# A change to a kernel

A Trainium2 kernel in raw Bass. Each change is traced through the code before it is run; then its result is given, and at the end why.

## The inputs

From the reference program:

~~~python
D_MODEL = 2048
BATCH = 1
SEQ = 256
DEPTH = 1
HEAD_DIM = 128
ROPE_THETA = 10000.0
Q_BLOCK = 128
LN_EPS = 1e-5
DEEPNORM_ALPHA = (2 * DEPTH) ** 0.25
DEEPNORM_BETA = (8 * DEPTH) ** -0.25
FFN_HIDDEN = 256 * ((8 * D_MODEL // 3 + 255) // 256)
NSA_HEADS = 8
NSA_KV_GROUPS = 2
NSA_HPG = NSA_HEADS // NSA_KV_GROUPS
CMP_BLOCK = 32
CMP_STRIDE = 16
CMP_HIDDEN = 2 * HEAD_DIM
SEL_BLOCK = 64
SEL_TOPK = 16
WIN = 512
DIL_PATTERNS = ((128, 1), (512, 4), (2048, 16))
N_DIL = len(DIL_PATTERNS)
DIL_HPG = 4
DIL_HEADS = N_DIL * DIL_HPG
NSA_Q_W = NSA_HEADS * HEAD_DIM
NSA_KV_W = NSA_KV_GROUPS * HEAD_DIM
NSA_GATE_W = NSA_HEADS * 3
DIL_W = DIL_HEADS * HEAD_DIM
IN_SIZES = (NSA_Q_W, NSA_KV_W, NSA_KV_W, NSA_KV_W, NSA_KV_W, NSA_KV_W, NSA_KV_W, NSA_GATE_W,
            DIL_W, DIL_W, DIL_W, D_MODEL, D_MODEL)
IN_WIDTH = sum(IN_SIZES)
BRANCH_A_W = NSA_HEADS * HEAD_DIM
BRANCH_B_W = DIL_HPG * HEAD_DIM
kernel_name = "hybrid_nsa_dilated_macaron_deepnorm"
~~~

The reference program's inputs, by name, type and shape:

~~~text
x: float32 [1, 256, 2048]
ffn1_w_gate: float32 [1, 2048, 5632]
ffn1_w_up: float32 [1, 2048, 5632]
ffn1_w_down: float32 [1, 5632, 2048]
ln_ffn1_g: float32 [1, 2048]
ln_ffn1_b: float32 [1, 2048]
w_in: float32 [1, 2048, 11288]
cmp_k_pos: float32 [1, 32, 128]
cmp_k_w1: float32 [1, 4096, 256]
cmp_k_w2: float32 [1, 256, 128]
cmp_v_pos: float32 [1, 32, 128]
cmp_v_w1: float32 [1, 4096, 256]
cmp_v_w2: float32 [1, 256, 128]
w_branch_a: float32 [1, 1024, 2048]
w_branch_b: float32 [1, 512, 2048]
w_o: float32 [1, 2048, 2048]
ln_mix_g: float32 [1, 2048]
ln_mix_b: float32 [1, 2048]
ffn2_w_gate: float32 [1, 2048, 5632]
ffn2_w_up: float32 [1, 2048, 5632]
ffn2_w_down: float32 [1, 5632, 2048]
ln_ffn2_g: float32 [1, 2048]
ln_ffn2_b: float32 [1, 2048]
~~~

## The kernel

This version passes the check below. Parts that the changes do not touch are left out, as marked.

~~~python
from contextlib import ExitStack
import numpy as np
import concourse.bass as bass
from concourse import mybir
F32 = mybir.dt.float32
F32R = mybir.dt.float32r
ALU = mybir.AluOpType
ACT = mybir.ActivationFunctionType
AX_X = mybir.AxisListType.X
P = 128
D = 2048
TOKENS = 256
TILES = TOKENS // P
HEAD = 128
HIDDEN = 5632
COLS = 512
KT = D // P
FT = HIDDEN // P
RING = 4
SLOT_KT = 2
SLOT = SLOT_KT * COLS
LAG = 2
BANKS = 4
OUT_PIECES = ((0, 1024), (1024, 1536), (1536, D))
# ... lines 25 to 30 stand in the diff
ALPHA = 2.0 ** 0.25
EPS = 1e-5
FFN_UNIT = 4.0
UNIT = (FFN_UNIT, 1.0, FFN_UNIT)
SCALE = HEAD ** -0.5
MASKED = -1e30
GU_CHUNKS = HIDDEN // COLS
GU_SLOTS = KT // SLOT_KT
DOWN_SLOTS = FT // SLOT_KT
OUT_CHUNKS = D // COLS
GROUPS = 2
HPG = 4
NSA_HEADS = GROUPS * HPG
CMP_BLOCK, CMP_STRIDE = 32, 16
N_CMP = (TOKENS - CMP_BLOCK) // CMP_STRIDE + 1
CMP_HIDDEN = 2 * HEAD
CMP_SLOTS = CMP_BLOCK // 4
N_BLK = GROUPS * N_CMP
WIDE = 66
PATTERNS = ((128, 1), (512, 4), (2048, 16))
NSA_GATES = NSA_HEADS * 3
W_GATE0 = 2560
GELU_C = (2.0 / np.pi) ** 0.5
DIL0 = W_GATE0 + NSA_GATES
MIX_ORDER = [("kv", 1024), ("kv", 1536), ("kv", 2048), ("q", 0), ("q", 512)]
for _p in range(3):
    MIX_ORDER += [("q", DIL0 + _p * 512), ("k", DIL0 + 1536 + _p * 512), ("v", DIL0 + 3072 + _p * 512)]
MIX_ORDER += [("gate", DIL0 + 4608 + _n * 512) for _n in range(8)]
CHUNK_BUF = [0, 1, 2, 3, 4, 5, 6, 7, 8, 9, 10, 11, 12, 13, 0, 1, 2, 5, 6, 7, 3, 4]
SPREAD_FROM, SPREAD = 4, 4
MIX_SEQ = [(_o, _s) for _o in range(SPREAD_FROM) for _s in range(8)]
for _n in range(4 * SPREAD):
    MIX_SEQ += [(SPREAD_FROM + _n // 4, 2 * _n % 8), (SPREAD_FROM + _n // 4, 2 * _n % 8 + 1), (("cmp", _n // 8), _n % 8)]
MIX_SEQ += [(_o, _s) for _o in range(SPREAD_FROM + SPREAD, len(MIX_ORDER)) for _s in range(8)]
MIX_SLOTS = len(MIX_SEQ)
CHUNK_END = {_o: _n for _n, (_o, _s) in enumerate(MIX_SEQ) if _s == 7}
ENDED = {_n: _o for _o, _n in CHUNK_END.items() if _o in range(len(MIX_ORDER))}
CMP_END = [CHUNK_END[("cmp", _v)] for _v in range(2)]
CMP_BANK = BANKS - 1
SLC, WINDOW, CMP, DIL = range(4)
Z_PIECES = ((0, 512), (512, 1024), (1024, 2048))
PIECES = 2 * SPLIT + KT // SLOT_KT - SPLIT
UNITS = [(SLC, 0, 44), (WINDOW, 0, 0), (SLC, 1, 0), (WINDOW, 1, 0), (CMP, 0, 0), (CMP, 1, 0),
         (DIL, 0, 86), (DIL, 1, 106), (DIL, 2, 131)]
CLASSES = 4
def by_class(u):
    kind, g, _ = UNITS[u]
    return kind == DIL and PATTERNS[g][1] % CLASSES == 0
def n_blocks(u):
    return 2 if UNITS[u][0] == CMP or by_class(u) else 3
class Plan:
    def __init__(self):
# ... lines 83 to 87 left out
def plan():
# ... lines 89 to 94 left out
    def ffn(f):
        for j in range(GU_SLOTS):
# ... lines 97 to 103 left out
    for j in range(GU_SLOTS):
# ... lines 105 to 189 left out
def build(nc, x, w1_gate, w1_up, w1_down, ln1_g, ln1_b, w_in, ck_pos, ck_w1, ck_w2, cv_pos, cv_w1, cv_w2,
          w_a, w_b, w_o, ln2_g, ln2_b, w2_gate, w2_up, w2_down, ln3_g, ln3_b, rope_c, masks_c, small_c, out):
    (w1_gate, w1_up, w1_down, ln1_g, ln1_b, w_in, ck_pos, ck_w1, ck_w2, cv_pos, cv_w1, cv_w2, w_a, w_b, w_o,
     ln2_g, ln2_b, w2_gate, w2_up, w2_down, ln3_g, ln3_b) = (
        a[0] for a in (w1_gate, w1_up, w1_down, ln1_g, ln1_b, w_in, ck_pos, ck_w1, ck_w2, cv_pos, cv_w1, cv_w2,
# ... lines 195 to 198 left out
    with ctx:
        def sb(name, shape, dt=F32, stack=ctx):
            return stack.enter_context(nc.sbuf_tensor(name, shape, dt))
        def sem(name):
            return ctx.enter_context(nc.semaphore(name))
# ... lines 204 to 213 left out
        raw = sb("raw", [P, RING, SLOT])
        w_hi = sb("w_hi", [P, RING, SLOT], F32R)
        w_lo = sb("w_lo", [P, RING, SLOT], F32R)
# ... lines 217 to 233 left out
        gate_t = sb("gate_t", [P, TILES, COLS], F32, over)
        hid = sb("hid", [P, TILES, COLS], F32, over)
        over.close()
        chunks_lo = sb("chunks_lo", [P, 8, TILES, COLS])
# ... lines 238 to 246 left out
        chunks_hi = sb("chunks_hi", [P, 6, TILES, COLS])
        rot_q = sb("rot_q", [P, TILES, COLS])
        rot_k = sb("rot_k", [P, TILES, COLS])
        rot_tmp = sb("rot_tmp", [P, TILES, COLS])
# ... lines 251 to 285 left out
        by_token = [nc.dram_tensor(f"by_token{v}", [TOKENS, COLS], F32, kind="Internal").ap() for v in range(3)]
# ... lines 287 to 291 left out
        raw_loaded = [sem(f"raw_loaded{r}") for r in range(RING)]
        hi_done = sem("hi_done")
        lo_done = sem("lo_done")
        slots_used = sem("slots_used")
        acc_emptied = [sem("acc_emptied0"), sem("acc_emptied1")]
        bank_filled = sem("bank_filled")
        bank_emptied = [sem(f"bank_emptied{b}") for b in range(BANKS)]
        hi_moved = sem("hi_moved")
        x_loaded = [sem(f"x_loaded{q}") for q in range(len(X_PARTS))]
        small_loaded = sem("small_loaded")
        consts_loaded = sem("consts_loaded")
        mix_consts_loaded = sem("mix_consts_loaded")
        cw2_loaded = sem("cw2_loaded")
        ln_nat_loaded = sem("ln_nat_loaded")
        resid_ready = sem("resid_ready")
        gate_tanh = sem("gate_tanh")
        var_ready = sem("var_ready")
        var_biased = sem("var_biased")
        std_ready = sem("std_ready")
        norm_ready = sem("norm_ready")
        first_half_affine = sem("first_half_affine")
        z_dve = sem("z_dve")
        z_act = sem("z_act")
        lo_pairs = sem("lo_pairs")
        stats_done = sem("stats_done")
        roped = sem("roped")
        blk_ready = sem("blk_ready")
        blk_rounded = sem("blk_rounded")
        blk_split = sem("blk_split")
        gelu_in = sem("gelu_in")
        gelu_tanh = sem("gelu_tanh")
        gelu_out = sem("gelu_out")
        folds_ready = sem("folds_ready")
        pads_zeroed = sem("pads_zeroed")
        wg_rounded = sem("wg_rounded")
        wg_split = sem("wg_split")
        max_ready = sem("max_ready")
        probs_ready = sem("probs_ready")
        o_ready = sem("o_ready")
        dil_shift = sem("dil_shift")
        v_saved = [sem("v_saved0"), sem("v_saved1")]
        v_by_class = [sem("v_by_class0"), sem("v_by_class1")]
        o_saved = sem("o_saved")
        o_by_class = sem("o_by_class")
        dil_exp = sem("dil_exp")
        ob_ready = sem("ob_ready")
        merged = sem("merged")
        dve_step = sem("dve_step")
        pool_step = sem("pool_step")
        out_ready = sem("out_ready")
        stored = sem("stored")
        tile0_full = sem("tile0_full")
        tile0_summed = sem("tile0_summed")
        zeros_ready = sem("zeros_ready")
        half_loaded = sem("half_loaded")
        half_rounded = sem("half_rounded")
        table_loaded = sem("table_loaded")
        gu_slot = [0, 0]
        down_slot = [GU_CHUNKS * 2 * GU_SLOTS, 0]
        mix_slot = down_slot[0] + OUT_CHUNKS * DOWN_SLOTS
        tail_slot = mix_slot + MIX_SLOTS
        TAIL_SLOTS = OUT_CHUNKS * 6 + OUT_CHUNKS * GU_SLOTS
        gu_slot[1] = tail_slot + TAIL_SLOTS
        down_slot[1] = gu_slot[1] + GU_CHUNKS * 2 * GU_SLOTS
        ahead = [0, SPLIT]
        gu_acc = [0, 0]
        down_acc = [2 * GU_CHUNKS, 0]
        mix_acc = down_acc[0] + OUT_CHUNKS
        ab_acc = mix_acc + len(MIX_ORDER)
        o_acc = ab_acc + 2 * OUT_CHUNKS
        gu_acc[1] = o_acc + OUT_CHUNKS
        down_acc[1] = gu_acc[1] + 2 * GU_CHUNKS
        assert all(v % 4 == 0 for v in (*gu_slot, *down_slot, mix_slot, tail_slot))
        assert all(v % 2 == 0 for v in (*gu_acc, *down_acc, mix_acc, ab_acc, o_acc))
        def ring_turn(n0, i, per, s):
            return i * (per // RING) + (n0 + s) // RING + 1
        def load_slot(sp, src, n0, i, per, s):
            if not (isinstance(i, int) and n0 + i * per + s < RING):
                sp.wait_ge(lo_done, i * per + (n0 + s - RING + 1))
            r = (n0 + s) % RING
            dst = raw[:, r, :].rearrange("p (t n) -> p t n", n=src.shape[2])
            sp.dma_start(dst, src).then_inc(raw_loaded[r], 16)
        spare = {mix_slot: (act_hi, act_lo, KT // 2), gu_slot[1]: (oT_hi, oT_lo, 0)}
        LAST_SPARE = OUT_CHUNKS * DOWN_SLOTS - RING
        def weights(n0, s):
            if n0 in spare and s < SPARE:
                t, kt = spare[n0][s], spare[n0][2]
                return [t[:, kt + 4 * v:kt + 4 * v + 4, :].rearrange("p k n -> p (k n)") for v in range(2)]
            if n0 == down_slot[1] and s >= LAST_SPARE:
                e = s - LAST_SPARE
                t, kt = (act_hi, act_lo)[e // 2], e % 2 * (KT // 2)
                return [t[:, kt + 4 * v:kt + 4 * v + 4, :].rearrange("p k n -> p (k n)") for v in range(2)]
            r = (n0 + s - (SPARE if mix_slot <= n0 < gu_slot[1] else 2 * SPARE if n0 >= gu_slot[1] else 0)) % RING
            return w_hi[:, r, :], w_lo[:, r, :]
        def round_slot(act, n0, i, per, s):
            r = (n0 + s) % RING
            act.wait_ge(raw_loaded[r], ring_turn(n0, i, per, s) * 16)
            if n0 in spare and isinstance(i, int) and i == 0 and s < SPARE:
                act.wait_ge(slots_used, down_slot[0] if n0 == mix_slot else tail_slot + 6 * OUT_CHUNKS)
            elif n0 == down_slot[1] and s >= LAST_SPARE:
                act.wait_ge(slots_used, down_slot[1])
            elif n0 in spare and isinstance(i, int) and i == 0 and s < SPARE + RING:
                act.wait_ge(slots_used, n0 + s - RING + 1 - SPARE)
            elif not (isinstance(i, int) and n0 + i * per + s < RING):
                act.wait_ge(slots_used, i * per + (n0 + s - RING + 1))
            nc.scalar.activation(weights(n0, s if isinstance(i, int) and i == 0 else s + per)[0], raw[:, r, :],
                                 ACT.Copy).then_inc(hi_done, 1)
        def split_slot(dve, n0, i, per, s):
            r = (n0 + s) % RING
            hi, lo = weights(n0, s if isinstance(i, int) and i == 0 else s + per)
            dve.wait_ge(hi_done, i * per + (n0 + s + 1))
            nc.vector.tensor_tensor(lo, raw[:, r, :], hi.bitcast(F32), ALU.subtract).then_inc(lo_done, 1)
        def multiply_slot(pe, a_hi, a_lo, kt0, pair, first, last, n0, i, per, s, tiles=range(TILES)):
            b_hi, b_lo = weights(n0, s if isinstance(i, int) and i == 0 else s + per)
            outs = [(k, tile) for k in range(SLOT_KT) for tile in tiles]
            pe.wait_ge(hi_done, i * per + (n0 + s + 1))
            for k, tile in outs:
                o, at = acc[:, 2 * pair + tile, :], slice(tile * P, (tile + 1) * P)
                hi = b_hi[:, k * COLS:(k + 1) * COLS]
# ... lines 411 to 413 left out
            for k, tile in outs:
                o, at = acc[:, 2 * pair + tile, :], slice(tile * P, (tile + 1) * P)
                lo = b_lo[:, k * COLS:(k + 1) * COLS]
# ... lines 417 to 461 left out
        def round_pair(act, name, dst, scale=1.0):
            t = T[name]
            wait_filled(act, t)
            if name[0] == "oT" and name[1] >= 4:
                for d, v in zip(in_token_order(name, dst), by_class_in_bank(name)):
                    ins = nc.scalar.activation(d, v, ACT.Copy)
                ins.then_inc(hi_moved, 1)
                return
            nc.scalar.activation(dst, bank[:, t.bank, :], ACT.Copy, scale=scale).then_inc(hi_moved, 1)
# ... lines 471 to 488 left out
        w_gu = [(w1_gate, w1_up), (w2_gate, w2_up)]
        w_dn = [w1_down, w2_down]
        def rows(w):
            return w.rearrange("(t p) n -> p t n", p=P)
        def bank_use(name, i):
            return i + T[name].use
        mix_src = []
        for order, s in MIX_SEQ:
            if order not in range(len(MIX_ORDER)):
                w = (ck_w1, cv_w1)[order[1]]
                mix_src.append(rows(w)[:, 4 * s:4 * s + 4, :])
            else:
                col = MIX_ORDER[order][1]
                mix_src.append(rows(w_in)[:, 2 * s:2 * s + 2, col:col + COLS])
        for n in range(OUT_CHUNKS):
            for w, ns in ((w_a, 4), (w_b, 2)):
                mix_src += [rows(w)[:, 2 * s:2 * s + 2, n * COLS:(n + 1) * COLS] for s in range(ns)]
        for n in range(OUT_CHUNKS):
            mix_src += [rows(w_o)[:, 2 * s:2 * s + 2, n * COLS:(n + 1) * COLS] for s in range(8)]
        assert len(mix_src) == MIX_SLOTS + TAIL_SLOTS
        merge_at = {6 * n + 5 + 3: n for n in range(OUT_CHUNKS)}
        def gate_chunk(act, order):
            wait_acc_full(act, mix_slot + CHUNK_END[order] + 1)
            b = CHUNK_BUF[order]
            last = ("pv", 3, 1) if b < 3 else ("pv", 6, 1) if b >= 5 else ("qT", 5, 1)
            wait_filled(act, T[last])
            nc.scalar.activation(chunk_buf(order), acc_pair(mix_acc + order), ACT.Tanh, scale=0.5) \
                .then_inc(acc_emptied[(mix_acc + order) % 2], 1)
        def move_heads(act, name, t):
            u = name[1]
            wait_filled(act, t)
            src = bank[:, t.bank, :].rearrange("p (h n) -> p h n", n=P)
            dst = qT if name[0] == "qT" else kT
            if by_class(u):
                src = src.rearrange("p h (a r) -> p h a r", r=CLASSES)
                dst = dst.rearrange("p h (r t a) -> p t h a r", r=CLASSES, t=TILES)[:, name[2]]
            else:
                dst = dst[:, :, name[2] * P:(name[2] + 1) * P]
            nc.scalar.activation(dst, src, ACT.Copy).then_inc(bank_emptied[t.bank], 1)
        n_exps = [1 if kind == CMP else 2 * HPG for kind, _, _ in UNITS]
        exps_before = [sum(n_exps[:u]) for u in range(len(UNITS) + 1)]
        def exponentials(act, u, heads):
            kind = UNITS[u][0]
            if kind == CMP and heads.start:
                return
            act.wait_ge(max_ready, u + 1)
            if kind == CMP:
                v = s0[:, 0, 0:8 * N_CMP]
                nc.scalar.activation(v, v, ACT.Exp, scale=SCALE).then_inc(probs_ready, 1)
                return
            for e in heads:
                v = s0[:, e] if e < HPG else s1[:, e - HPG, 0:P] if by_class(u) else s1[:, e - HPG]
                nc.scalar.activation(v, v, ACT.Exp, bias=negmax[:, u, e:e + 1], scale=SCALE,
                                     accum_out=sums[:, u, e:e + 1]).then_inc(probs_ready, 1)
        block = ctx.enter_context(nc.Block())
        @block.sync
        def _(sp):
            def load_x(q):
# ... lines 547 to 556 stand in the diff
            def gu_chunk(f, i):
                for h in range(2):
# ... lines 559 to 566 stand in the diff
                            for q in ((1,), (2,), (), (3, 4))[s] if s < 4 else ():
                                load_x(q)
                            if s == 4:
                                load_vectors()
            def load_vectors():
                for v, a in enumerate((ln1_g, ln1_b, ln2_g, ln2_b)):
                    sp.dma_start(vec_rows[16 * v:16 * v + 16, :], a.rearrange("(t p) -> t p", p=P)) \
                        .then_inc(consts_loaded, 16)
                sp.dma_start(pos_rows[:, 0, :], ck_pos).then_inc(consts_loaded, 16)
                sp.dma_start(pos_rows[:, 1, :], cv_pos).then_inc(consts_loaded, 16)
            def ffn(f):
                gu_chunk(f, 0)
                if f == 0:
                    load_ln(0)
                with sp.Fori(1, GU_CHUNKS) as i:
                    gu_chunk(f, i)
                if f == 1:
                    sp.wait_ge(resid_ready, 2)
                    load_ln(2)
                with sp.Fori(0, 2) as i:
                    for c in range(2):
                        for s in range(DOWN_SLOTS):
                            src = rows(w_dn[f])[:, 2 * s:2 * s + 2, bass.ds(i * (2 * COLS) + c * COLS, COLS)]
                            load_slot(sp, src, down_slot[f], i, 2 * DOWN_SLOTS, c * DOWN_SLOTS + s)
            def load_ln(which):
                g, b = ((ln1_g, ln1_b), (ln2_g, ln2_b), (ln3_g, ln3_b))[which]
                for v, a in enumerate((g, b)):
                    sp.dma_start(ln_nat[:, v, :], a.rearrange("(a n) -> a n", a=1).broadcast_to([P, D])) \
                        .then_inc(ln_nat_loaded, 16)
            ffn(0)
            for pos in range(MIX_SLOTS + TAIL_SLOTS):
                load_slot(sp, mix_src[pos], mix_slot, 0, 0, pos)
                if pos == 4:
                    sp.wait_ge(slots_used, mix_slot)
                    sp.dma_start(rope[:, :, :, :], rope_c).then_inc(mix_consts_loaded, 16)
                    sp.dma_start(masks[:, :, :], masks_c).then_inc(mix_consts_loaded, 16)
                    sp.dma_start(small[:, 0:n_small], small_c[:, 0:n_small]).then_inc(mix_consts_loaded, 16)
                    sp.dma_start(wg_raw.rearrange("p (t n) -> p t n", n=NSA_GATES),
                                 rows(w_in)[:, :, W_GATE0:W_GATE0 + NSA_GATES]) \
                        .then_inc(mix_consts_loaded, 16)
                if pos == 32:
                    sp.wait_ge(resid_ready, 1)
                    for v, w in enumerate((ck_w2, cv_w2)):
                        sp.dma_start(cw2[:, v, :, :], w.rearrange("(t p) n -> p t n", p=P)) \
                            .then_inc(cw2_loaded, 16)
                for u in (7, 8):
                    g = UNITS[u][1]
                    c = mix_acc + 7 + 3 * g
                    if pos == CHUNK_END[7 + 3 * g] + LAG + RING + 2:
                        sp.wait_ge(acc_emptied[c % 2], c // 2 + 1)
                        sp.dma_start(by_token[g].rearrange("(t p) n -> p t n", p=P), chunk_buf(7 + 3 * g)) \
                            .then_inc(v_saved[g - 1], 16)
                    if pos == pl.at[("qT", u, 1)] + LAG + RING + 2:
                        wait_moved(sp, T[("qT", u, 1)])
                        sp.wait_ge(v_saved[g - 1], 16)
                        for r in range(2):
                            sp.dma_start(chunk_buf(5 + 3 * g)[64 * r:64 * r + 64], class_rows(by_token[g], r)) \
                                .then_inc(v_by_class[g - 1], 16)
                if pos == pl.at[("pv", 6, 1)] + LAG + RING + 1:
                    for tile in range(TILES):
                        wait_moved(sp, T[("pv", 6, tile)])
                    sp.wait_ge(probs_ready, exps_before[7])
                    sp.wait_ge(o_ready, 8)
                    sp.dma_start(by_token[0].rearrange("(t p) n -> p t n", p=P), o_dil[0]).then_inc(o_saved, 16)
                    for t, rows_ in zip(stats_by_token, (negmax, sums)):
                        sp.dma_start(t.rearrange("(t p) n -> p t n", p=P), rows_[:, 6].rearrange("p (t n) -> p t n", t=TILES)) \
                            .then_inc(o_saved, 16)
                if pos == pl.at[("pv", 6, 1)] + LAG + RING + 4:
                    sp.wait_ge(o_saved, 48)
                    for r in range(2):
                        half = slice(64 * r, 64 * r + 64)
                        sp.dma_start(o_b[half], class_rows(by_token[0], r)).then_inc(o_by_class, 16)
                        for t, rows_ in zip(stats_by_token, (negmax, sums)):
                            sp.dma_start(rows_[half, len(UNITS)].rearrange("p (t n) -> p t n", t=TILES), class_rows(t, r)) \
                                .then_inc(o_by_class, 16)
                if pos == MIX_SLOTS + 8:
                    wait_filled(sp, T[("oT", 5)])
                    load_ln(1)
            ffn(1)
            out_t = out[0].rearrange("(t p) d -> p t d", p=P)
            for n in range(TILES * len(OUT_PIECES)):
                tile, (lo, hi) = n // len(OUT_PIECES), OUT_PIECES[n % len(OUT_PIECES)]
                sp.wait_ge(out_ready, n + 1)
                sp.dma_start(out_t[:, tile, lo:hi], resid[:, tile, lo:hi]).then_inc(stored, 16)
            sp.wait_ge(stored, 16 * TILES * len(OUT_PIECES))
        @block.scalar
        def _(act):
            def gu_chunk(f, i, peel):
                per, c0 = 2 * GU_SLOTS, gu_acc[f]
# ... lines 656 to 663 stand in the diff
                        x_pairs(s)
                    if peel and f == 1 and SPLIT <= s < GU_SLOTS:
                        x_piece(1, s + SPLIT)
                    if s == GU_SLOTS - 1 + LAG:
                        act.wait_ge(slots_used, i * per + (gu_slot[f] + GU_SLOTS))
                        if not (peel and f == 0):
                            act.wait_ge(acc_emptied[1], i + (c0 // 2))
# ... lines 671 to 681 stand in the diff
                dst = hT_hi[:, bass.ds(i * 4 + (2 * half - 4), 2), :] if not isinstance(i, int) else \
                    hT_hi[:, i * 4 + 2 * half - 4:i * 4 + 2 * half - 2, :]
                nc.scalar.activation(dst, bank[:, half, :].rearrange("p (k n) -> p k n", k=2), ACT.Copy).then_inc(hi_moved, 1)
            def x_pairs(j):
                round_pair(act, ("x", 0, j), pair_of(act_hi, 2 * j))
            def x_piece(f, p):
                ln = 1 if f == 1 else 0
                t, kt, src, mid, tok = norm_piece(f, p)
                wait_filled(act, t)
                if p == 2 * SPLIT:
                    act.wait_ge(slots_used, (gu_slot[1] if ln else mix_slot) + SPARE)
                if ln or p >= 2:
                    act.wait_ge(lo_pairs, PIECES * ln + max(p - 1, 0))
                n = src.shape[1] // 2
                for k in range(2):
                    at = 32 * ln + kt + k
                    ins = nc.scalar.activation(mid[:, k], src[:, k * n:(k + 1) * n],
                                               ACT.Identity, bias=vecT[:, at + 16:at + 17], scale=vecT[:, at:at + 1])
                if p < 2 * SPLIT and p % 2 == 0:
                    ins.then_inc(first_half_affine, 1)
                    act.wait_ge(first_half_affine, SPLIT * ln + p // 2 + 1)
                else:
                    ins.then_inc(bank_emptied[t.bank], 1)
                    wait_moved(act, t)
                nc.scalar.activation(act_hi[:, kt:kt + 2, tok], mid, ACT.Copy).then_inc(hi_moved, 1)
            def down(f):
                for s in range(OUT_CHUNKS * DOWN_SLOTS):
                    round_slot(act, down_slot[f], 0, 0, s)
                    if s in (5, 6):
                        round_h(f, GU_CHUNKS, s - 5)
            def deviation(which, tile):
                act.wait_ge(var_ready, 2 * which + tile + 1)
                nc.scalar.activation(ln_s[:, 5, tile:tile + 1], mv[:, tile, 1:2], ACT.Sqrt,
                                     bias=ln_s[:, 6, which % 2:which % 2 + 1]).then_inc(std_ready, 1)
            def layer_norm_act(which):
                f, n0 = ("mix", 1)[which], (mix_slot, gu_slot[1])[which]
                for s in range(SPARE):
                    round_slot(act, n0, 0, 0, s)
                deviation(which, 0)
                round_slot(act, n0, 0, 0, 2)
                x_piece(f, 0)
                x_piece(f, 1)
                x_piece(f, 2)
                deviation(which, 1)
                x_piece(f, 3)
                round_slot(act, n0, 0, 0, 3)
                x_piece(f, 4)
                x_piece(f, 5)
                x_piece(f, 6)
                x_piece(f, 7)
            act.wait_ge(zeros_ready, 3)
# ... lines 733 to 741 left out
            for pos in range(MIX_SLOTS):
                if pos >= SPLIT:
                    round_slot(act, mix_slot, 0, 0, pos)
                if SPLIT <= pos < GU_SLOTS:
                    x_piece("mix", pos + SPLIT)
                if pos == 17:
                    act.wait_ge(mix_consts_loaded, 64)
                    nc.scalar.activation(wg_hi, wg_raw.rearrange("p (t n) -> p t n", n=NSA_GATES), ACT.Copy) \
                        .then_inc(wg_rounded, 1)
                if pos in (24, 30):
                    v = (pos - 24) // 6
                    act.wait_ge(blk_ready, v + 1)
                    nc.scalar.activation(blk_hi[v], blk[:, :, :, :].rearrange("p j g n -> p j (g n)"), ACT.Copy) \
# ... lines 755 to 761 left out
                for name in pl.by_pos.get(pos - LAG, ()):
                    t = T[name]
                    if name[0] in ("kcT", "vcT"):
                        wait_filled(act, t)
                        nc.scalar.activation(kcvcT[:, int(name[0] == "vcT")].rearrange("p g n -> p (g n)"),
                                             bank[:, t.bank, :], ACT.Copy).then_inc(bank_emptied[t.bank], 1)
                    elif name[0] == "gates":
                        wait_filled(act, t)
                        nc.scalar.activation(gate_sum, bank[0:2 * NSA_GATES, t.bank, 0:TOKENS], ACT.Copy) \
# ... lines 771 to 774 left out
                                             .rearrange("p (t n) -> p t n", t=TILES), ACT.Tanh, scale=0.5) \
                            .then_inc(bank_emptied[t.bank], 1)
                    elif name[0] == "kcmp":
                        wait_filled(act, t)
                        nc.scalar.activation(kcmpT[:, :], bank[:, t.bank, 0:GROUPS * N_CMP], ACT.Copy, scale=0.5) \
                            .then_inc(bank_emptied[t.bank], 1)
                    elif name[0] == "vcmp":
                        wait_filled(act, t)
                        nc.scalar.activation(vcmp[:, :, :], bank[0:N_CMP, t.bank, 0:GROUPS * HEAD]
                                             .rearrange("p (g n) -> p g n", g=GROUPS), ACT.Copy, scale=0.5) \
                            .then_inc(bank_emptied[t.bank], 1)
                    elif name[0] in ("qT", "kT"):
                        move_heads(act, name, t)
                    elif name[0] == "pv" and UNITS[name[1]][0] == DIL:
                        wait_filled(act, t)
                        p_ = UNITS[name[1]][1]
                        act.wait_ge(resid_ready, 1)
                        nc.scalar.activation(o_dil[p_][:, name[2], :], bank[:, t.bank, :], ACT.Copy) \
                            .then_inc(bank_emptied[t.bank], 1)
                    elif name[0] == "oT":
                        round_pair(act, name, pair_of(oT_hi, 2 * name[1]))
                if pos in exp_at:
                    exponentials(act, exp_at[pos], range(HPG))
                if pos - 1 in exp_at:
                    exponentials(act, exp_at[pos - 1], range(HPG, 2 * HPG))
                if pos == pl.at[("pv", len(UNITS) - 1, 1)] + LAG + 2:
                    act.wait_ge(dil_shift, 1)
                    nc.scalar.activation(dilw[:, 1], dilw[:, 0], ACT.Exp).then_inc(dil_exp, 1)
            for pos in range(TAIL_SLOTS):
                round_slot(act, tail_slot, 0, 0, pos)
                if pos == LAG - 1:
                    gate_chunk(act, len(MIX_ORDER) - 1)
                for d in range(2):
                    if pos - LAG - d in merge_at:
                        n = merge_at[pos - LAG - d]
                        round_pair(act, ("m", n, d), pair_of(act_hi, 4 * n + 2 * d), 0.5)
            layer_norm_act(1)
            gu_chunk(1, 0, True)
            with act.Fori(1, GU_CHUNKS) as i:
                gu_chunk(1, i, False)
            down(1)
            for tile in range(TILES):
                deviation(2, tile)
        @block.vector
        def _(dve):
            steps = [0]
            def link(ins):
                steps[0] += 1
                ins.then_inc(dve_step, 1)
                dve.wait_ge(dve_step, steps[0])
            def gu_chunk(f, i, peel):
                per = 2 * GU_SLOTS
# ... lines 827 to 834 stand in the diff
                        x_pairs(s)
                    if peel and f == 1 and SPLIT <= s < GU_SLOTS:
                        split_piece(1, s + SPLIT)
                    if f == 0 and peel and s == 11:
                        t = T[("setup",)]
                        wait_filled(dve, t)
                        nc.vector.tensor_copy(vecT[:, :], bank[:, t.bank, 0:128]).then_inc(bank_emptied[t.bank], 1)
                    if peel and f == 1 and s >= 10:
                        for step in ((0,), (1, 2), (3,), (4,), (5, 6), (7,))[s - 10]:
                            residual(1, step)
                    if not peel and s == 1:
                        up_half(f, i)
                    if not peel and s in (5, 6):
                        split_h(f, i, s - 5)
                    if s == GU_SLOTS - 1 + LAG:
                        dve.wait_ge(gate_tanh, i + (GU_CHUNKS * f + 1))
                        nc.vector.scalar_tensor_tensor(gate_t[:, :, :], gate_t[:, :, :], 1.0, acc_pair(0), ALU.add,
                                                       ALU.mult).then_inc(acc_emptied[0], 1)
            def up_half(f, i):
                per, c0 = 2 * GU_SLOTS, gu_acc[f]
                dve.wait_ge(slots_used, i * per + gu_slot[f])
                dve.wait_ge(acc_emptied[0], i + (c0 // 2))
                if not (isinstance(i, int) and i == 1):
                    dve.wait_ge(bank_filled, i * 2 + (T[("h", f, 0, 0)].k - 2))
                nc.vector.tensor_tensor(hid[:, :, :], gate_t[:, :, :], acc_pair(1), ALU.mult).then_inc(acc_emptied[1], 1)
            def split_h(f, i, half):
                dve.wait_ge(hi_moved, i * 2 + (moved[("h", f, 0, half)] + 1 - 2))
                if isinstance(i, int):
                    k0 = slice(i * 4 + 2 * half - 4, i * 4 + 2 * half - 2)
                else:
                    k0 = bass.ds(i * 4 + (2 * half - 4), 2)
                nc.vector.tensor_tensor(hT_lo[:, k0, :], bank[:, half, :].rearrange("p (k n) -> p k n", k=2),
                                        hT_hi[:, k0, :].bitcast(F32), ALU.subtract).then_inc(bank_emptied[half], 1)
            def x_pairs(j):
                split_pair(dve, ("x", 0, j), pair_of(act_lo, 2 * j), pair_of(act_hi, 2 * j))
            def split_piece(f, p):
                _, kt, _, mid, tok = norm_piece(f, p)
                dve.wait_ge(hi_moved, moved[("x", f, p)] + 1)
                nc.vector.tensor_tensor(act_lo[:, kt:kt + 2, tok], mid, act_hi[:, kt:kt + 2, tok].bitcast(F32),
                                        ALU.subtract).then_inc(lo_pairs, 1)
            def residual(which, step):
                c, part = divmod(step, 2)
                if step == 0:
                    wait_filled(dve, T[("x", "mix" if which == 0 else 1, 7)])
                    dve.wait_ge(ln_nat_loaded, 32 * (which + 1))
                v = resid[:, :, c * COLS:(c + 1) * COLS]
                w = ln_nat[:, part, c * COLS:(c + 1) * COLS].unsqueeze(1).broadcast_to([P, TILES, COLS])
                ins = nc.vector.tensor_tensor(v, v, w, (ALU.mult, ALU.add)[part])
                if step < 2 * OUT_CHUNKS - 1:
                    link(ins)
                else:
                    ins.then_inc(resid_ready, 1)
            def add_chunk(f, i, c, unit, n_slots, slot0, acc0):
                col = i * (2 * COLS) + c * COLS
                cs = slice(col, col + COLS) if isinstance(i, int) else bass.ds(col, COLS)
# ... lines 890 to 901 left out
            def sum_last(which, tile):
# ... lines 903 to 906 left out
                v = resid[:, tile, D - COLS:D]
# ... lines 908 to 914 left out
            def variance(which, tile):
                dve.wait_ge(stats_done, 6 * (which + 1))
                link(nc.vector.bn_stats(stats[:, tile, OUT_CHUNKS - 1, :], resid[:, tile, D - COLS:D]))
# ... lines 918 to 1151 left out
            for pos in range(MIX_SLOTS):
                if pos >= SPLIT:
                    split_slot(dve, mix_slot, 0, 0, pos)
                if SPLIT <= pos < GU_SLOTS:
# ... lines 1156 to 1261 left out
                        n = merge_at[pos - LAG - d]
                        kt = 4 * n + 2 * d
                        split_pair(dve, ("m", n, d), pair_of(act_lo, kt), pair_of(act_hi, kt), 0.5)
                o_pos = pos - 6 * OUT_CHUNKS - LAG
                if o_pos >= 0 and o_pos % 8 == 7:
                    c = o_pos // 8
                    if c == 0:
                        dve.wait_ge(resid_ready, 1)
                    add_chunk_static(c)
            layer_norm(1)
            gu_chunk(1, 0, True)
            with dve.Fori(1, GU_CHUNKS) as i:
                gu_chunk(1, i, False)
            down(1)
            for tile in range(TILES):
                last_norm(tile)
        @block.tensor
        def _(pe):
            def x_task(f, j):
                t = T[("x", f, j)]
                if f == 0:
                    if j == 0:
                        pe.wait_ge(small_loaded, 16)
                    if j < 2 or j % 2 == 0:
                        pe.wait_ge(x_loaded[j if j < 2 else j // 2 + 1], 16)
                wait_bank_free(pe, t)
                transpose_pair(resid, 2 * P * j, t.bank)
            def norm_task(f, j):
                t, ln = T[("x", f, j)], 1 if f == 1 else 0
                if j < SPLIT:
                    tile, q = divmod(j, 2)
                    pe.wait_ge(z_dve, 6 * ln + j + 1)
                    wait_bank_free(pe, t)
                    for k in range(4):
                        mm = nc.tensor.transpose(bank[:, t.bank, k * P:(k + 1) * P],
                                                 resid[:, tile, (4 * q + k) * P:(4 * q + k + 1) * P], ident)
                    mm.then_inc(bank_filled, 1)
                    return
                pe.wait_ge(z_dve, 6 * ln + 6)
                wait_bank_free(pe, t)
                transpose_pair(resid, 2 * P * j, t.bank)
            def keep_warm(n):
                for _ in range(n):
                    nc.tensor.matmul(bank[:, 3, 0:P], hid[:, 0, 0:P], hid[:, 0, 0:P], start=True, stop=True)
            def first_chunk(n0, c0):
                pe.wait_ge(zeros_ready, 1)
                keep_warm(WARM_START[0])
                x_task(0, 0)
                keep_warm(WARM_START[1])
                for s in range(GU_SLOTS):
                    wait_moved(pe, T[("x", 0, s)])
                    first_chunk_slot(s, c0 % 2)
# ... lines 1314 to 1332 stand in the diff
                        mm = nc.tensor.matmul(o, act_hi[:, 2 * s + k, at], b_lo[:, k * COLS:(k + 1) * COLS], start=False,
                                              stop=s == GU_SLOTS - 1 and k == SLOT_KT - 1)
                mm.then_inc(slots_used, 1)
            def first_chunk_by_tile(f, n0, c):
                ln = 1 if f == 1 else 0
                wait_acc_free(pe, c, 0, 2, 0)
                def slot(s, p, tiles):
                    pe.wait_ge(lo_pairs, PIECES * ln + p + 1)
                    multiply_slot(pe, act_hi, act_lo, 2 * s, c % 2, s == 0, s == GU_SLOTS - 1, n0, 0, 0, s, tiles)
                for s in range(SPLIT):
                    if s in (0, 3):
                        norm_task(f, 1 + s // 3)
                    slot(s, s, (0,))
                for s in range(SPLIT):
                    if s:
                        norm_task(f, 2 + s)
                    slot(s, SPLIT + s, (1,))
                for s in range(SPLIT, GU_SLOTS):
                    if s < SPLIT + 2:
                        norm_task(f, 2 + s)
                    slot(s, SPLIT + s, range(TILES))
            def by_tile(n, split=SPLIT):
                steps = [(s, range(TILES)) for s in range(n - split)]
                return steps + [(s, (tile,)) for tile in range(TILES) for s in range(n - split, n)]
            def h_task(f, i, half):
                t = T[("h", f, 0, half)]
                if half == 0:
                    pe.wait_ge(acc_emptied[1], i + (gu_acc[f] // 2))
                if not (isinstance(i, int) and i - 1 + t.use == 0):
                    pe.wait_ge(bank_emptied[half], i + (t.use - 1))
                transpose_pair(hid, 2 * P * half, half)
            def gu_chunk(f, i, peel):
                n0, per, c0 = gu_slot[f], 2 * GU_SLOTS, gu_acc[f]
                for h in range(2):
                    if peel and h == 0:
                        if f == 0:
                            first_chunk(n0, c0)
                            setup_task()
                        else:
                            first_chunk_by_tile(f, n0, c0)
                        continue
                    wait_acc_free(pe, c0, i, 2, h)
                    for s in range(GU_SLOTS):
                        multiply_slot(pe, act_hi, act_lo, 2 * s, h, s == 0, s == GU_SLOTS - 1, n0, i, per,
                                      h * GU_SLOTS + s)
                        if not peel and h == 0 and s == 3:
                            for half in range(2):
                                h_task(f, i, half)
            def setup_task():
                t = T[("setup",)]
                pe.wait_ge(consts_loaded, 16 * 6)
# ... lines 1384 to 1594 left out
            def cmp_slot(v, s, n):
# ... lines 1596 to 1602 left out
                pe.wait_ge(hi_done, n + 1)
# ... lines 1604 to 1610 left out
            for pos in range(GU_SLOTS, MIX_SLOTS):
# ... lines 1612 to 1692 left out
~~~

## The check

Each version is built for the chip and then run in the instruction-level simulator with its race detector on. The run must end, and the outputs must be finite and agree with the reference within bounds. A version can fail by a data race, a semaphore race, a deadlock, NaN or inf, wrong values, a read of memory that it has not written, or a refusal by the build. The simulator fills memory that was never written with NaN and refuses most reads of bytes that still belong to an earlier tile. The race detector takes semaphore waits and drains, with what follows from them, as order. Queue order serves between TensorE's matmuls and transposes, except in the row-tile case below; on another engine it does not order a compute instruction's write after an earlier compute instruction's read, whatever the distance. It also counts as data races, when nothing orders them, two engines on one PSUM bank and 32-partition quadrant, reads included; two matmuls from different row tiles of one tiling mode into one bank and quadrant; and two Pool instructions in which different Q7 cores both read or both write the same 16 partitions, the cores being counted from each operand's start partition. A wait on an engine's compute instruction covers its earlier compute instructions. Most reads of SBUF or PSUM bytes last written under another tensor's name are refused, padding included.

## Change 1, to the kernel above

~~~diff
--- before.py
+++ after.py
@@ -25,6 +25,7 @@
 LAST_SPLIT = 8
 WARM_START = (6, 5)
 X_FIRST = 2
+IN_HALVES = 2
 X_PARTS = ((0, 256), (256, 512), (512, 1024), (1024, 1536), (1536, D))
 SPLIT = 4
 SPARE = 2
@@ -547,10 +548,10 @@
                 cs = slice(*X_PARTS[q])
                 sp.dma_start(resid[:, :, cs], x[0].rearrange("(t p) d -> p t d", p=P)[:, :, cs]) \
                     .then_inc(x_loaded[q], 16)
-            def first_weights():
-                src = rows(w1_gate)[:, 0:2, 0:COLS]
-                sp.dma_start(raw[:, 0, 0:COLS], src[:, 0, :]).then_inc(half_loaded, 16)
-                sp.dma_start(raw[:, 0, COLS:SLOT], src[:, 1, :]).then_inc(raw_loaded[0], 16)
+            def first_weights(s):
+                src = rows(w1_gate)[:, 2 * s:2 * s + 2, 0:COLS]
+                sp.dma_start(raw[:, s, 0:COLS], src[:, 0, :]).then_inc(half_loaded, 16)
+                sp.dma_start(raw[:, s, COLS:SLOT], src[:, 1, :]).then_inc(raw_loaded[s], 16)
             n_small = TILES * N_CMP + TILES
             load_x(0)
             sp.dma_start(ident, small_c[:, n_small:]).then_inc(small_loaded, 16)
@@ -559,8 +560,8 @@
                     for s in range(GU_SLOTS):
                         src = rows(w_gu[f][h])[:, 2 * s:2 * s + 2, bass.ds(i * COLS, COLS)]
                         peel = f == 0 and isinstance(i, int) and h == 0
-                        if peel and s == 0:
-                            first_weights()
+                        if peel and s < IN_HALVES:
+                            first_weights(s)
                         else:
                             load_slot(sp, src, gu_slot[f], i, 2 * GU_SLOTS, h * GU_SLOTS + s)
                         if peel:
@@ -656,8 +657,8 @@
                 for s in range(2 * GU_SLOTS):
                     if peel and f == 0 and s <= X_FIRST:
                         x_pairs(s)
-                    if peel and f == 0 and s == 0:
-                        first_round()
+                    if peel and f == 0 and s < IN_HALVES:
+                        first_round(s)
                     elif not (peel and s < ahead[f]):
                         round_slot(act, gu_slot[f], i, per, s)
                     if peel and f == 0 and X_FIRST < s < GU_SLOTS:
@@ -671,11 +672,11 @@
                         nc.scalar.activation(gate_t[:, :, :], acc_pair(0), ACT.Tanh, scale=0.5).then_inc(gate_tanh, 1)
                     if not peel and s in (5, 6):
                         round_h(f, i, s - 5)
-            def first_round():
-                act.wait_ge(half_loaded, 16)
-                nc.scalar.activation(w_hi[:, 0, 0:COLS], raw[:, 0, 0:COLS], ACT.Copy).then_inc(half_rounded, 1)
-                act.wait_ge(raw_loaded[0], 16)
-                nc.scalar.activation(w_hi[:, 0, COLS:SLOT], raw[:, 0, COLS:SLOT], ACT.Copy).then_inc(hi_done, 1)
+            def first_round(s):
+                act.wait_ge(half_loaded, 16 * (s + 1))
+                nc.scalar.activation(w_hi[:, s, 0:COLS], raw[:, s, 0:COLS], ACT.Copy).then_inc(half_rounded, 1)
+                act.wait_ge(raw_loaded[s], 16)
+                nc.scalar.activation(w_hi[:, s, COLS:SLOT], raw[:, s, COLS:SLOT], ACT.Copy).then_inc(hi_done, 1)
             def round_h(f, i, half):
                 t = T[("h", f, 0, half)]
                 act.wait_ge(bank_filled, i * 2 + (t.k + 1 - 2))
@@ -827,8 +828,8 @@
                 for s in range(2 * GU_SLOTS):
                     if peel and f == 0 and s <= X_FIRST:
                         x_pairs(s)
-                    if peel and f == 0 and s == 0:
-                        dve.wait_ge(half_rounded, 1)
+                    if peel and f == 0 and s < IN_HALVES:
+                        dve.wait_ge(half_rounded, s + 1)
                     if not (peel and s < ahead[f]):
                         split_slot(dve, gu_slot[f], i, per, s)
                     if peel and f == 0 and X_FIRST < s < GU_SLOTS:
@@ -1314,19 +1315,21 @@
             def first_chunk_slot(s, pair):
                 b_hi, b_lo = w_hi[:, s % RING, :], w_lo[:, s % RING, :]
                 outs = [(acc[:, 2 * pair + tile, :], slice(tile * P, (tile + 1) * P)) for tile in range(TILES)]
-                if s == 0:
-                    pe.wait_ge(half_rounded, 1)
+                if s < IN_HALVES:
+                    pe.wait_ge(half_rounded, s + 1)
                 else:
                     pe.wait_ge(hi_done, s + 1)
                 for k in range(SLOT_KT):
-                    if k and s + 1 < GU_SLOTS:
+                    if k and 0 < s < GU_SLOTS - 1:
                         x_task(0, s + 1)
-                    if k and s == 0:
-                        pe.wait_ge(hi_done, 1)
+                    if k and s < IN_HALVES:
+                        pe.wait_ge(hi_done, s + 1)
                     hi = b_hi[:, k * COLS:(k + 1) * COLS]
                     for o, at in outs:
                         nc.tensor.matmul(o, act_hi[:, 2 * s + k, at], hi, start=s == 0 and k == 0, stop=False)
                         nc.tensor.matmul(o, act_lo[:, 2 * s + k, at], hi, start=False, stop=False)
+                if s == 0:
+                    x_task(0, 1)
                 pe.wait_ge(lo_done, s + 1)
                 for k in range(SLOT_KT):
                     for o, at in outs:
~~~

### Trace

1. The hunks, in order.
   - `IN_HALVES = 2` is added.
   - `first_weights(s)` on sync fills `raw[:, s]` with two DMAs. They increment `half_loaded` and `raw_loaded[s]`.
   - The sync loop calls it for s = 0 and 1.
   - The scalar loop calls `first_round(s)` for s = 0 and 1.
   - `first_round(s)` waits for `half_loaded` at 16·(s+1) and `raw_loaded[s]` at 16. It writes `w_hi[:, s]` and increments `half_rounded`, then `hi_done`.
   - The vector loop waits for `half_rounded` at s+1 for both slots.
   - `first_chunk_slot` on tensor waits for `half_rounded` at s+1, then `hi_done` at s+1. `x_task(0, 1)` moves behind the high matmuls of slot 0.

2. Bounds and shapes. For s = 1, `src = rows(w1_gate)[:, 2:4, 0:512]`, and `src[:, 0, :]` is [128, 512]. The destinations are `raw[:, 1, 0:512]` and `raw[:, 1, 512:1024]`, inside a ring of 4 slots of 1024. Together they write the same 4096 bytes per partition that the single `load_slot` wrote. Source and destination are both F32, so no cast is asked of the sync queue. The shapes are in order.

3. Ring counting for slot 1. `raw_loaded[1]` used to gain 16 from the one DMA of `load_slot`. It now gains 16 from the second half alone, while the first half goes to `half_loaded`. The next user of the slot is s = 5, where `ring_turn` is 0 + 5 // 4 + 1 = 2, so that wait is for 32. The load for s = 5 waits for `lo_done` at 5 − 4 + 1 = 2, which the split of slot 1 supplies. `ring_turn` therefore keeps its meaning.

4. What does sync do between the two users of `half_loaded`? At i = 0, h = 0, s = 0 it calls `first_weights(0)`, whose first DMA increments `half_loaded` by 16. The tuple `((1,), (2,), (), (3, 4))[0]` then gives `load_x(1)`, a bare DMA. At s = 1 `first_weights(1)` issues another DMA with `.then_inc(half_loaded, 16)`. Neither `first_weights` nor `load_x` contains a wait, so both increments of `half_loaded` can be in flight together.

5. What does the reader rely on? `first_round(0)` executes `act.wait_ge(half_loaded, 16 * (s + 1))`, which is 16, then reads `raw[:, 0, 0:COLS]`. The maximum of the semaphore is now 32. The Trainium skill's DMA page says that each participating DMA engine posts its own +1 when its data lands, that the engines finish independently, and that two DMAs in flight on one semaphore can satisfy a wait before the earlier one has landed. A [128, 512] tile spreads over 16 engines. Nine increments from slot 0's half and seven from slot 1's half make 16, with part of `raw[:, 0, 0:512]` still unwritten.

6. Could queue order on sync close this? The same page says that DMAs through one engine or queue are not ordered in completion, so issuing slot 0's half first does not make the first 16 belong to it. Strongly ordered semaphore writes order an engine's own earlier writes, but say nothing about the other fifteen engines.

7. Could another wait on the scalar queue close it? Before `first_round(0)` stands `x_pairs(0)`, which waits for a PE transpose that needed `small_loaded` and `x_loaded[0]`. Neither concerns weights. `raw_loaded[0]` is awaited only after the first activation has read its half, and it belongs to a different DMA. Nothing on ACT holds back sync's issue of the second increment either. The wait at 16 stays open to increments from both DMAs.

8. The wait at 32 for s = 1 needs all increments of both DMAs, since 32 is the total. That one is exact. Only the intermediate threshold of 16 is ambiguous. The printed multi-DMA semaphores avoid this shape: `consts_loaded` is awaited at 16·6 for six DMAs, `mix_consts_loaded` at 64 for four, `o_saved` at 48 for three, and `x_loaded` has one semaphore per part. Before the change `half_loaded` had a single DMA, so 16 was exact there.

9. `half_rounded` values. ACT increments it once per first half: 1 in `first_round(0)`, 2 in `first_round(1)`. Both come from one engine in order. PE waits for 1 and 2, DVE for 1 and 2. `hi_done` still gains one per slot, so slot 2's ordinary `hi_done` wait at 3 matches.

10. Data order for slot 1 on PE. At k = 0 it reads `w_hi[:, 1, 0:512]` after `half_rounded` 2. At k = 1 it waits for `hi_done` 2, covering columns 512 to 1023. The low pass waits for `lo_done` 2. DVE's `split_slot` for slot 1 waits for `hi_done` at 2, whose ACT instruction follows the first-half activation, and a wait on an engine's compute instruction covers its earlier compute instructions. This side is ordered.

11. Does moving `x_task(0, 1)` deadlock?
    - PE slot 0 waits for `half_rounded` 1 and `hi_done` 1, both given by `first_round(0)`, which precedes `x_pairs(1)` on ACT. PE then issues the transposes of task 1 and waits for `lo_done` 1.
    - DVE reaches `split_slot` 0 before its own `x_pairs(1)`, so `lo_done` 1 arrives.
    - Slot 1 on PE then needs `wait_moved` for x 1, supplied by ACT and DVE after task 1.
    - At slot 1, k = 1 `x_task(0, 2)` is issued, before the `hi_done` 2 wait. ACT's `first_round(1)` comes before `x_pairs(2)` and needs only DMAs.
    - The middle trip s = 7 issues task 8, s = 14 issues task 15, and s = 15 issues none. All tasks 1 to 15 appear once and in the old order, so `bank_filled` counts stay the same. No cycle appears.

12. Weighing. The new increments on `half_loaded` at s = 1 are unordered with ACT's wait for 16, and this holds on every schedule in the detector's sense, since no printed edge links them. A stale read of `raw[:, 0, 0:512]`, possibly NaN-filled, is the consequence and occurs only on some completion timings. The semaphore race ranks first. The forecast is a failure reported as a semaphore race on `half_loaded`.

Verdict before the run: it fails with a semaphore race (chance of passing: 5 in 100).

### Result

The version failed with a semaphore race.

~~~text
SemaphoreRace: Activation (I-1614) waits for semaphore $167 half_loaded >= 16, which can be met by SP (I-54) (incremented it to 16) and also by SP (I-57) (incremented it to 32): on hardware the wait may pass after either.
~~~

## Trying a fix

Step 5 found this fault. The message's wait of Activation for `half_loaded` >= 16 is the one in `first_round(0)`. SP's I-54 and I-57 are the first DMAs of `first_weights(0)` and `first_weights(1)`, with totals 16 and 32. Each half needs its own semaphore.

~~~diff
--- before.py
+++ after.py
@@ -345,5 +345,5 @@
         tile0_summed = sem("tile0_summed")
         zeros_ready = sem("zeros_ready")
-        half_loaded = sem("half_loaded")
+        half_loaded = [sem(f"half_loaded{s}") for s in range(IN_HALVES)]
         half_rounded = sem("half_rounded")
         table_loaded = sem("table_loaded")
@@ -551,5 +551,5 @@
             def first_weights(s):
                 src = rows(w1_gate)[:, 2 * s:2 * s + 2, 0:COLS]
-                sp.dma_start(raw[:, s, 0:COLS], src[:, 0, :]).then_inc(half_loaded, 16)
+                sp.dma_start(raw[:, s, 0:COLS], src[:, 0, :]).then_inc(half_loaded[s], 16)
                 sp.dma_start(raw[:, s, COLS:SLOT], src[:, 1, :]).then_inc(raw_loaded[s], 16)
             n_small = TILES * N_CMP + TILES
@@ -674,5 +674,5 @@
                         round_h(f, i, s - 5)
             def first_round(s):
-                act.wait_ge(half_loaded, 16 * (s + 1))
+                act.wait_ge(half_loaded[s], 16)
                 nc.scalar.activation(w_hi[:, s, 0:COLS], raw[:, s, 0:COLS], ACT.Copy).then_inc(half_rounded, 1)
                 act.wait_ge(raw_loaded[s], 16)
~~~

Each `half_loaded[s]` receives 16 from one DMA and is awaited at 16, so no other increment can meet the wait. `half_rounded` still counts to 2 from one engine in order, and the later reuse of `raw_loaded[1]` is held by `lo_done`. The cost is one more semaphore; the message's number 167 leaves likely room below 256. A use of `half_loaded` in a left-out line is the small remaining risk, with a fault hidden so far. Chance of passing: 92 in 100.

The patched version passed the check.

The pass confirms that one semaphore per first half removes the race on `half_loaded`; the patched version was not run on a chip. The patch cures the fault: it adds no order between the two DMAs, so both may still be in flight together, and it keeps all of change 1. It gives up only one more semaphore. The room below 256 was only forecast as likely, because some lines are left out; the build accepted it.

## Why change 1 failed

The deciding rule is that a wait below the total of a semaphore that DMAs increment is exact only if the increments it does not count are ordered after the wait or after those it counts. The check lists the semaphore race, and the Trainium skill's DMA page gives the physical reason. Before the change, the semaphore's single DMA protected these lines.

A chip would be exposed too: that page reports stale partitions observed on trn2 with such sharing. This kernel's own stale read is not run.

The trace in hindsight. The forecast was right. Step 5 decided it, and steps 4, 6 and 7 closed the possible orders on sync and ACT. The pass of the patched version, which leaves the rest of change 1 in place, bears out for the simulator what steps 3 and 9 to 11 concluded: the `raw_loaded[1]` count, the `half_rounded` values, the slot 1 data order and the moved `x_task(0, 1)`. Step 7 speaks for the ACT queue, though a few ACT lines before its loop are left out. The message confirms that none of them closes the race. Step 11 is wrong in its count: `GU_SLOTS` is `KT // SLOT_KT`, which is 16 // 2 = 8, so s = 1 to 6 issue tasks 2 to 7, s = 7 issues none, and there are no tasks 8 to 15. Its conclusion stands, since tasks 1 to 7 each appear once and in the old order.

To carry over. When a one-shot DMA load is widened to several slots, check whether its completion semaphore now collects increments from DMAs in flight together while a wait uses less than their total; if the increments that the wait does not count are ordered neither after the wait nor after those it counts, give each in-flight slot its own semaphore, add the missing order, or wait for the total.
